# A change to a kernel

A Trainium2 kernel in raw Bass. Each change is traced through the code before it is run; then its result is given, and at the end why.

## The inputs

From the reference program:

~~~python
D_MODEL = 1024
BATCH = 1
SEQ = 512
DEPTH = 2
N_MIXERS = 2
N_RET_LAYERS = (DEPTH + 1) // 2
N_CONV_LAYERS = DEPTH // 2
RET_HEADS = 4
RET_DK = 256
RET_DV = 512
RET_QK = RET_HEADS * RET_DK
RET_V = RET_HEADS * RET_DV
RET_IN = 2 * RET_QK + 2 * RET_V
RET_CHUNK = 128
ROPE_BASE = 10000.0
CONV_WIDTH = 31
MOE_GROUPS = 4
MOE_EXPERTS_PER_GROUP = 8
MOE_EXPERTS = MOE_GROUPS * MOE_EXPERTS_PER_GROUP
MOE_TOPK = 2
MOE_FF = 512
MOE_BLOCK = 128
NORM_EPS = 1e-6
kernel_name = "hybrid_retention_conformer_hmoe"
_drawn_inputs = setup_inputs
def setup_inputs(seed: int = 0) -> dict:
    key = jax.random.key(seed)
    ks = iter(jax.random.split(key, 32))
    D = D_MODEL
    f32 = jnp.float32
    def nrm(shape, scale):
        return jax.random.normal(next(ks), shape, f32) * scale
    x = jax.random.normal(next(ks), (BATCH, SEQ, D), f32)
    offs = jax.random.randint(next(ks), (BATCH, 1), 0, 1024, dtype=jnp.int32)
    positions = (jnp.arange(SEQ, dtype=jnp.int32)[None, :] + offs).astype(jnp.int32)
    return {
        "x": x,
        "positions": positions,
        "norm_mix_g": 1.0 + nrm((DEPTH, D), 0.01),
        "norm_ffn_g": 1.0 + nrm((DEPTH, D), 0.01),
        "ret_w_in": nrm((N_RET_LAYERS, D, RET_IN), D ** -0.5),
        "ret_head_g": 1.0 + nrm((N_RET_LAYERS, RET_V), 0.01),
        "ret_w_out": nrm((N_RET_LAYERS, RET_V, D), RET_V ** -0.5),
        "conv_w_pw1": nrm((N_CONV_LAYERS, D, 2 * D), D ** -0.5),
        "conv_b_pw1": nrm((N_CONV_LAYERS, 2 * D), 0.01),
        "conv_w_dw": nrm((N_CONV_LAYERS, CONV_WIDTH, D), CONV_WIDTH ** -0.5),
        "conv_b_dw": nrm((N_CONV_LAYERS, D), 0.01),
        "conv_ln_g": 1.0 + nrm((N_CONV_LAYERS, D), 0.01),
        "conv_ln_b": nrm((N_CONV_LAYERS, D), 0.01),
        "conv_w_pw2": nrm((N_CONV_LAYERS, D, D), D ** -0.5),
        "conv_b_pw2": nrm((N_CONV_LAYERS, D), 0.01),
        "moe_w_rg": nrm((DEPTH, D, MOE_GROUPS), D ** -0.5),
        "moe_b_rg": nrm((DEPTH, MOE_GROUPS), 0.01),
        "moe_w_re": nrm((DEPTH, D, MOE_EXPERTS), D ** -0.5),
        "moe_b_re": nrm((DEPTH, MOE_EXPERTS), 0.01),
        "moe_w_gate": nrm((DEPTH, MOE_EXPERTS, D, MOE_FF), D ** -0.5),
        "moe_w_up": nrm((DEPTH, MOE_EXPERTS, D, MOE_FF), D ** -0.5),
        "moe_w_down": nrm((DEPTH, MOE_EXPERTS, MOE_FF, D), MOE_FF ** -0.5),
        "final_norm_g": 1.0 + nrm((D,), 0.01),
    }
def setup_inputs(seed=0):
    import zlib
    import numpy as np
    out = dict(_drawn_inputs(seed))
    spreads = {}
    factors = {'ret_head_g': 12.794,
     'conv_b_pw1': 3.908,
     'conv_b_dw': 3.539,
     'conv_ln_g': 33.315,
     'conv_ln_b': 32.31,
     'conv_b_pw2': 21.432,
     'moe_b_rg': 15.118,
     'final_norm_g': 32.057,
     'norm_ffn_g': 5.572,
     'moe_b_re': 4.593}
    for name, (base, spread) in spreads.items():
        noise = np.random.default_rng([zlib.crc32(name.encode()), seed]).standard_normal(out[name].shape)
        drawn = base * np.exp(spread * noise) if base else spread * noise
        out[name] = jnp.asarray(drawn.astype(out[name].dtype))
    for name, factor in factors.items():
        out[name] = (out[name] * factor).astype(out[name].dtype)
    return out
~~~

## The kernel

This version passes the check below. Parts that the changes do not touch are left out, as marked.

~~~python
from contextlib import ExitStack
import numpy as np
import concourse.bass as bass
from concourse import mybir
ALU = mybir.AluOpType
ACT = mybir.ActivationFunctionType
F32 = mybir.dt.float32
F32R = mybir.dt.float32r
I32 = mybir.dt.int32
U32 = mybir.dt.uint32
AX = mybir.AxisListType.X
P = 128
S = 512
D = 1024
NT = S // P
KT = D // P
HEADS, DK, DV = 4, 256, 512
QK, RV = HEADS * DK, HEADS * DV
WIDTH = 31
PAD = WIDTH - 1
# ... lines 21 to 25 left out
BLK = 32
QW = D // 4
GRP = 8
NBLK = 72
# ... lines 30 to 33 left out
NWT = 4
TILES = 8
C_ID, C_TRI, C_ONE, C_IOTA, C_MOD = 0, 128, 256, 384, 456
C_INV, C_QOFF, C_REV4, C_REV32, C_A = 584, 585, 586, 590, 622
C_EYE, NCONST = 630, 662
G_MIX, G_FFN, G_HEAD, B_PW1, B_DW, LN_G, LN_B, W_DW = 0, 16, 32, 48, 64, 72, 80, 88
NPAR = W_DW + KT * WIDTH
DEPTH = 3
# ... lines 42 to 49 left out
class Link:
    def __init__(self, eng, sem):
        self.eng, self.sem, self.n = eng, sem, 0
    def sent(self, ins):
        ins.then_inc(self.sem, 1)
        self.n = self.n + 1
    def wait(self):
        self.eng.wait_ge(self.sem, self.n)
# ... lines 58 to 60 left out
def program(nc, x_in, pos_in, const_in, decay_in, par_in, w_qk, w_v, w_g, w_out, w_pw1, w_pw2, b_pw2,
            w_router, b_router, w_gu0, w_gu1, w_down, g_final, out):
    with ExitStack() as ctx:
        def sb(name, shape, dt=F32):
            return ctx.enter_context(nc.sbuf_tensor(name, shape, dt))
        def sem(name):
            return ctx.enter_context(nc.semaphore(name))
        def sems(name, n):
            return [sem(f"{name}{i}") for i in range(n)]
        def next_tensor():
            return -(-nc.sbuf_base // 32) * 32
        ps = ctx.enter_context(nc.psum_tensor("ps", [P, 8, 512], F32))
        ring_at = next_tensor()
        ring = sb("ring", [P, NSLOT, SLOT])
        x = sb("x", [P, NT, D])
        hT_at = next_tensor()
        hT = sb("hT", [P, KT, S])
        area_a_at = next_tensor()
        area_a = sb("area_a", [P, 4096])
        area_b_at = next_tensor()
        area_b = sb("area_b", [P, KT * (S + PAD)])
        area_c_at = next_tensor()
        area_c = sb("area_c", [P, 6144])
        trig_at = next_tensor()
        trig = sb("trig", [P, 2, S])
        const = sb("const", [P, NCONST])
        par = sb("par", [P, NPAR])
        wr = sb("wr", [P, NL, KT, NG + NE])
        bias_2 = sb("bias_2", [P, D])
        bias_r = sb("bias_r", [P, NL, NG + NE])
        small = sb("small", [P, 64])
        counting = sb("counting", [P, 2, P], F32R)
        cum = sb("cum", [P, NE + 2], I32)
        idx = sb("idx", [P, NBLK], I32)
        idx_s = sb("idx_s", [P, GRP], I32)
        wts = sb("wts", [P, 2, NT])
        pos = sb("pos", [P, 2 * NT])
        both_hot = sb("both_hot", [P, 2 * NT, BLK])
        block_rows = sb("block_rows", [P, NT, BLK])
        hg = sb("hg", [P, QW])
# ... lines 101 to 106 stand in the diff
        hT_hi = over("hT_hi", [P, KT, S], hT_at, 0)
        w_hi = over("w_hi", [P, NWT, 512], ring_at, 4 * SLOT)
        w_lo = over("w_lo", [P, NWT, 512], ring_at, 4 * SLOT + NWT * 512)
        hT_lo = over("hT_lo", [P, KT, S], ring_at, 5 * SLOT)
        oT_hi = over("oT_hi", [P, NT, S], area_a_at, 2048)
        oT_lo = over("oT_lo", [P, NT, S], area_c_at, 2048)
# ... lines 113 to 117 left out
        ones = const[:, C_ONE:C_ONE + P]
        eps = small[:, 0:1]
        ss = small[:, 4:8]
        rt = small[:, 8:12]
        rstd = small[:, 12:16]
        group_exp = small[:, 48:64]
        expert_exp = small[:, 16:20]
        x_rstd, x_rstd2, x_eps, x_ss, x_rt = (small[:, n:n + 4] for n in range(20, 40, 4))
# ... lines 126 to 129 left out
        diag_more = trig[:, :, :].rearrange("p a (m i) -> p (a m) i", i=BLK)
        v = area_b[:, 0:2048].rearrange("p (j s) -> p j s", j=NT)
        sg = area_b[:, 2048:4096].rearrange("p (j s) -> p j s", j=NT)
        uT = area_b[:, :].rearrange("p (c s) -> p c s", c=KT)
        qT = area_c[:, 0:1024].rearrange("p (d s) -> p d s", d=2)
        kT = area_c[:, 1024:2048].rearrange("p (d s) -> p d s", d=2)
        tmp = area_c[:, 2048:4096].rearrange("p (d s) -> p d s", d=4)
        ang, turns, low, wrap = (tmp[:, n, :] for n in range(4))
        sin, cos = trig[:, 0, :], trig[:, 1, :]
        decay = area_c[:, 4096:6144].rearrange("p (h s) -> p h s", h=HEADS)
# ... lines 140 to 146 stand in the diff
                 hT[:, 0:4, :].rearrange("p k s -> p (k s)"), hT[:, 4:8, :].rearrange("p k s -> p (k s)")]
        room = area_c[:, route_at:route_at + GRP * QW]
        logitsT = area_c[0:NG + NE, route_at:route_at + S]
# ... lines 150 to 159 left out
        count, blocks, upto = room[:, 1832:1864].bitcast(I32), room[:, 1864:1896], room[:, 1896:1928]
        places = [ring[:, n, :] for n in range(NSLOT)] + \
            [area_c[:, 0:SLOT], area_b[:, 0:SLOT], hT[:, :, :].rearrange("p k s -> p (k s)")]
# ... lines 163 to 168 stand in the diff
        decay_loaded = sem("decay_loaded")
        par_loaded = sem("par_loaded")
        router_loaded = sem("router_loaded")
        pos_loaded = sem("pos_loaded")
        gfin_loaded = sem("gfin_loaded")
        y_loaded = [sems(f"y_loaded{l}_", NT) for l in range(NL)]
        out_stored = sem("out_stored")
        dve_link = sem("dve_link")
        act_link = sem("act_link")
        root_ready = sem("root_ready")
        x_root_ready, x_scale_ready = sem("x_root_ready"), sem("x_scale_ready")
        xn_ready = sem("xn_ready")
        hT_mm = sem("hT_mm")
        hT_even = sem("hT_even")
        hT_odd = sem("hT_odd")
        hi_ready, lo_ready, tile_used = sem("hi_ready"), sem("lo_ready"), sem("tile_used")
        hThi_ready, hTlo_ready, oTlo_ready = sem("hThi_ready"), sem("hTlo_ready"), sem("oTlo_ready")
        combined = sem("combined")
        trig_arg = sem("trig_arg")
        trig_ready = sem("trig_ready")
        sc_mm, pv_mm, tr_mm = (sem(n) for n in ("sc_mm", "pv_mm", "tr_mm"))
        rot_ready, sT_ready, on_ready, x_added = (
            sem(n) for n in ("rot_ready", "sT_ready", "on_ready", "x_added"))
# ... lines 192 to 202 stand in the diff
            return sems(name, NL)
        wts_ready, rstd_ready, logitT_ready, logitT_mm, logit_mm, exp_arg, exp_ready, onehot_ready, rank_mm, cum_ready, spread_ready, idx_mm, idx_ready = (
            both(n) for n in ("wts_ready", "rstd_ready", "logitT_ready", "logitT_mm", "logit_mm", "exp_arg", "exp_ready", "onehot_ready", "rank_mm", "cum_ready",
# ... lines 206 to 221 left out
        pw1_tiles = 4 * TILES
        def diagonal(c, n):
            return diag[:, c, n, :] if n < DIAGS else diag_more[:, (n - DIAGS) * KT + c, :]
        def tile_column(output, k):
            return (k % 4) * D + (k // 4) * 512 if output else k * 512
# ... lines 227 to 229 left out
        def _(sp):
# ... lines 231 to 237 left out
            sp.dma_start(area_b[:, 0:S].bitcast(I32), pos_in.partition_broadcast(P)).then_inc(pos_loaded, 16)
# ... lines 239 to 255 left out
            def first_experts(l, tiles):
                sources = [(w_gu0, 0), (w_gu1, 0), (w_down, 0), (w_gu0, 1), (w_gu1, 1), (w_down, 1)]
                for s, (w, e) in enumerate(sources):
                    if s < 4:
                        sp.wait_ge(lo_ready, tiles[s])
                    elif s == 4:
                        sp.wait_ge(tile_used, NWT + tiles[4])
                    load_slot(s, w[l, e])
            first_experts(0, [ret_tiles - n * TILES for n in (3, 2, 1, 0, 0)])
            for l in range(NL):
# ... lines 266 to 310 left out
                if l == 0:
                    for n in range(2):
                        sp.wait_ge(lo_ready, ret_tiles + (n + 1) * TILES)
                        load_slot(n, w_pw2[n])
# ... lines 315 to 320 stand in the diff
                    load_slot(6, w_gu0[1, 2])
                    load_slot(7, w_gu1[1, 2])
                    sp.wait_ge(lo_ready, split + TILES)
# ... lines 324 to 326 left out
                    sp.wait_ge(tile_used, NWT + split + 2 * TILES)
# ... lines 328 to 334 left out
        def _(pool):
# ... lines 336 to 339 left out
            with pool.Fori(0, HEADS) as h:
                for s in range(4):
                    for k in range(TILES):
                        split_lo(4 * TILES * h + (s * TILES + k), k % NWT, s, tile_column(s == 3, k))
            scatter_bound = pool.to_reg(8 * S - 1)
            for l in range(NL):
                def scatter(b):
                    pool.indirect_dma_start(
                        y_dram[l], bass.IndirectOffsetOnAxis(ap=idx_s[:, b:b + 1].bitcast(U32), axis=0),
                        y_out[:, b, :], None, bounds_check=scatter_bound, oob_is_err=False) \
# ... lines 350 to 362 stand in the diff
                total = pool.value_load(cum[0:1, NE:NE + 1], min_val=NE, max_val=NBLK - GRP)
                steps = pool.value_load(cum[0:1, NE + 1:NE + 2], min_val=NE // GRP - 1, max_val=NBLK // GRP - 2)
                with pool.Fori(0, steps) as g:
# ... lines 366 to 387 left out
        def _(act):
            link = Link(act, act_link)
            def norm_roots(n, x_ready):
                for i in range(NT):
                    x_ready(i)
                    link.done(nc.scalar.activation(xn[:, i, :], x[:, i, :], ACT.Square, accum_out=ss[:, i:i + 1]))
                    nc.scalar.activation(rt[:, i:i + 1], ss[:, i:i + 1], ACT.Sqrt, bias=eps,
                                         scale=1.0 / D).then_inc(root_ready, 1)
# ... lines 396 to 398 left out
            def norm_hi(n, m, gain):
                for k in range(KT):
                    act.wait_ge(hT_mm, KT * n + k + 1)
                    nc.scalar.activation(hT_hi[:, k, :], ps[:, k, :], ACT.Copy,
                                         scale=par[:, gain + k:gain + k + 1]).then_inc(hThi_ready, 1)
# ... lines 404 to 431 left out
            act.dma_start(par[:, :], par_in).then_inc(par_loaded, 16)
            act.wait_ge(par_loaded, 16)
            norm_hi(0, 0, G_MIX)
            for h in range(HEADS):
# ... lines 436 to 441 left out
                if h == 0:
                    for i in range(NT):
                        act.wait_ge(x_loaded[i], 16)
                        link.sent(nc.scalar.activation(xn[:, i, :], x[:, i, :], ACT.Square,
# ... lines 446 to 448 left out
                    nc.scalar.activation(x_rt, x_ss, ACT.Sqrt, bias=eps, scale=1.0 / D).then_inc(x_root_ready, 1)
                split(0, NWT, TILES)
# ... lines 451 to 456 left out
                split(2, 0, NWT)
                act.wait_ge(tile_used, 4 * TILES * h + (2 * TILES + NWT))
                if h == 0:
                    act.wait_ge(x_scale_ready, 1)
                for i in range(NT):
                    nc.scalar.activation(v[:, i, :], ps[:, B + i, :], ACT.Copy, scale=x_rstd2[:, i:i + 1]) \
                        .then_inc(v_ready, 1)
                split(2, NWT, TILES)
                act.wait_ge(slot_loaded[3], 16 * h + 16)
                split(3, 0, NWT)
                act.wait_ge(tile_used, 4 * TILES * h + (3 * TILES + NWT))
                for i in range(NT):
                    nc.scalar.activation(sg[:, i, :], ps[:, A + i, :], ACT.Silu, scale=x_rstd[:, i:i + 1]) \
                        .then_inc(sg_ready, 1)
                for i in range(NT):
                    act.wait_ge(pv_mm, 4 * h + (i + 1))
                    nc.scalar.activation(squares[:, i, :], ps[:, B + i, :], ACT.Square,
                                         accum_out=ss[:, i:i + 1]).then_inc(act_head, 1)
                    act.wait_ge(act_head, 4 * h + (i + 1))
                    nc.scalar.activation(rt[:, i:i + 1], ss[:, i:i + 1], ACT.Sqrt, bias=x_eps[:, i:i + 1],
                                         scale=1.0 / DV).then_inc(oroot_ready, 1)
                for f in range(NT):
                    act.wait_ge(tr_mm, 4 * h + (f + 1))
                    nc.scalar.activation(oT_hi[:, f, :], ps[:, A + f, :], ACT.Copy,
                                         scale=par[:, 4 * h + G_HEAD + f:4 * h + G_HEAD + f + 1]).then_inc(oT_ready, 1)
                split(3, NWT, TILES)
            turned_x(1)
# ... lines 484 to 489 stand in the diff
                for n in range(first, last):
                    if n % TILES == 0:
                        s = n // TILES % 4
                        act.wait_ge(slot_loaded[s], expert_base(1, s) - in_conv[s] + (16 if n < pw1_tiles else 32))
                    split_hi(ret_tiles + n, n % NWT, n // TILES % 4, tile_column(False, n % TILES))
            split_conv(0, TILES)
            for j in range(4):
                split_conv((j + 1) * TILES, (j + 1) * TILES + NWT)
                act.wait_ge(tile_used, ret_tiles + (j + 1) * TILES + NWT)
                for c in (2 * j, 2 * j + 1):
                    if c >= 2:
                        act.wait_ge(u_ready, c - 1)
                    nc.scalar.activation(sig[:, c % 2, :], ps[:, 4 * (j % 2) + 2 + c % 2, :], ACT.Sigmoid,
# ... lines 503 to 518 stand in the diff
                                     scale=par[:, LN_G + k:LN_G + k + 1]).then_inc(zh_ready, 1)
                act.wait_ge(zh_ready, k + 1)
                nc.scalar.copy(hT_hi[:, k, :], z[:, k, :]).then_inc(hThi_ready, 1)
            split_conv(pw1_tiles + NWT, pw1_tiles + 2 * TILES)
# ... lines 523 to 526 left out
            norm_roots(3, lambda i: act.wait_ge(combined, NT + i + 1))
        @block.tensor
        def _(pe):
# ... lines 530 to 536 left out
            def turn_x(added, count):
                for k in range(KT):
                    for i in range(NT):
                        if k == 0:
                            pe.wait_ge(added, count - NT)
                        elif k == KT // 2:
                            pe.wait_ge(added, count - NT + i + 1)
                        last = nc.tensor.transpose(ps[:, k, i * P:(i + 1) * P], x[:, i, k * P:(k + 1) * P], ident)
                    last.then_inc(hT_mm, 1)
            def stay_awake(bank, times):
                for _ in range(times):
                    nc.tensor.matmul(ps[:, bank, :], ident, const[:, 0:512], start=True, stop=True)
# ... lines 549 to 552 left out
            def product(number, bank, weights_stand, operand=None, begin=True, last=True, tiles=range(TILES),
                        split=None, turned=None, done=None):
                tokens = operand or (hT_hi, hT_lo)
                for k in tiles:
                    w = (w_hi[:, k % NWT, :], w_lo[:, k % NWT, :])
# ... lines 558 to 622 left out
            def one_block(l, t, turn, s_gu0, s_gu1, s_down):
# ... lines 624 to 626 left out
                for n, (s, done) in enumerate(((s_gu0, gu_half), (s_gu1, gu_mm))):
                    pe.wait_ge(slot_loaded[s], 16 * turn + (expert_base(l, s) + 16))
                    for k in range(KT // 2):
                        for g in range(4):
                            last = nc.tensor.matmul(ps[32 * g:32 * g + 32, 2, 0:256], hgT[:, n * (KT // 2) + k, :],
                                                    gate_up[n][:, k, :, g * P:(g + 1) * P],
                                                    start=(n == 0 and k == 0), stop=(n == 1 and k == KT // 2 - 1),
                                                    tile_position=(0, 32 * g))
# ... lines 635 to 647 left out
            def experts(l):
                with pe.Fori(0, LOOPED // DEPTH) as turn:
                    for n in range(DEPTH):
                        slots = slots_of[n]
                        first = pe.value_load(cum[0:1, bass.ds(DEPTH * turn + n, 1)], min_val=0, max_val=NBLK - 2)
# ... lines 653 to 655 left out
                for e in range(LOOPED, NE):
                    first = pe.value_load(cum[0:1, e:e + 1], min_val=0, max_val=NBLK - 2)
# ... lines 658 to 660 left out
            pe.sem_inc(tile_used, NWT)
# ... lines 662 to 670 left out
            stay_awake(0, 4)
            with pe.Fori(0, HEADS // 2) as pair:
                for odd in range(2):
# ... lines 674 to 682 left out
                    for j in range(NT):
                        pe.wait_ge(v_ready, 4 * h + (j + 1))
                        for d in range(2):
                            last = nc.tensor.matmul(ps[:, B + j, 0:S - j * P], kT[:, d, j * P:(j + 1) * P],
                                                    qT[:, d, j * P:S], start=(d == 0), stop=(d == 1))
# ... lines 688 to 704 left out
                    for n, at in enumerate((B, A)):
                        if n:
                            pe.wait_ge(oTlo_ready, 4 * h + 4)
                        product(tile(3), at, False, operand=(oT_hi, oT_lo), tiles=range(4 * n, 4 * n + 4),
                                turned=(4 * h if n == 0 else None))
# ... lines 710 to 715 stand in the diff
            stay_awake(0, 2)
            for j in range(4):
# ... lines 718 to 728 stand in the diff
                        for r in range(4):
                            rows, cols = square(r, c)
# ... lines 731 to 753 stand in the diff
            for n in range(2):
                product(lambda k: ret_tiles + pw1_tiles + n * TILES + k, 4 * n, False, split=(2 * KT, 0),
                        done=pw2_mm)
            turn_x(x2_added, 2 * NT)
            route(1)
            experts(1)
        @block.vector
        def _(dve):
            link = Link(dve, dve_link)
            V = nc.vector
            def scale_norm(n, tiles=range(NT)):
                for i in tiles:
                    dve.wait_ge(root_ready, 4 * (n - 1) + i + 1)
                    link.done(V.reciprocal(rstd[:, i:i + 1], rt[:, i:i + 1]))
                    if n < 4:
                        V.tensor_scalar(xn[:, i, :], x[:, i, :], rstd[:, i:i + 1], None, ALU.mult) \
                            .then_inc(xn_ready, 1)
                    else:
                        V.scalar_tensor_tensor(out=xn[:, i, :], in0=x[:, i, :], scalar=rstd[:, i:i + 1],
                                               in1=gfin[:, :], op0=ALU.mult, op1=ALU.mult).then_inc(xn_ready, 1)
# ... lines 774 to 780 left out
            def norm_lo(n, m, gain):
                for k in range(KT):
                    dve.wait_ge(hThi_ready, KT * m + k + 1)
                    V.scalar_tensor_tensor(out=hT_lo[:, k, :], in0=ps[:, k, :], scalar=par[:, gain + k:gain + k + 1],
                                           in1=hT_hi[:, k, :].bitcast(F32), op0=ALU.mult, op1=ALU.subtract) \
                        .then_inc(hTlo_ready, 1)
            def first_max(l, scores, best, rev, n, oh, ready=None):
                shape = [P, NT, n]
                link.done(V.tensor_tensor(eq[:, :, 0:n], scores, best.unsqueeze(2).to_broadcast(shape), ALU.is_equal))
                link.done(V.tensor_tensor(eq[:, :, 0:n], eq[:, :, 0:n], rev.unsqueeze(1).to_broadcast(shape), ALU.mult))
                link.done(V.tensor_reduce(pick[:, :], eq[:, :, 0:n], AX, ALU.max))
                ins = V.tensor_tensor(oh, eq[:, :, 0:n], pick[:, :].unsqueeze(2).to_broadcast(shape), ALU.is_equal)
                if ready is None:
                    link.done(ins)
                else:
                    ins.then_inc(ready, 1)
            def know_rows(l, t):
                first = isinstance(t, int) and t == 0
# ... lines 799 to 808 left out
                V.tensor_scalar(pos[:, :], pos[:, :], -float(BLK), None, ALU.add).then_inc(hot_step[l], 1)
            def turned_block(l, t, gain):
                dve.wait_ge(t1_mm[l], t + 1)
                for c in range(2):
                    ins = V.tensor_tensor(
# ... lines 814 to 823 left out
            def route(l, gain):
# ... lines 825 to 872 left out
                V.scalar_tensor_tensor(out=pos[:, :], in0=base[:, :], scalar=float(BLK), in1=rank[:, :],
                                       op0=ALU.mult, op1=ALU.add).then_inc(hot_step[l], 1)
# ... lines 875 to 898 left out
                V.tensor_scalar(idx[:, :], table, 4.0, const[:, C_QOFF:C_QOFF + 1],
                                ALU.mult, ALU.add).then_inc(idx_ready[l], 1)
# ... lines 901 to 906 left out
                V.tensor_tensor(wts[:, 1, :], wts[:, 0, :], expert_exp, ALU.mult).then_inc(wts_ready[l], 1)
            def expert_blocks(l, gain):
                total = dve.value_load(cum[0:1, NE:NE + 1], min_val=NE, max_val=NBLK - 1)
                with dve.Fori(0, total) as t:
                    dve.wait_ge(silu_ready[l], t + 1)
                    V.tensor_tensor(a_e[:, :], sg_e[:, :], ps[:, 2, P:2 * P], ALU.mult).then_inc(act_ready[l], 1)
# ... lines 913 to 916 left out
            def combine(l, n):
                dve.wait_ge(wts_ready[l], 1)
                for i in range(NT):
                    dve.wait_ge(y_loaded[l][i], 16)
                    for k in range(2):
                        ins = V.scalar_tensor_tensor(out=x[:, i, :], in0=ytile[i][:, k * D:(k + 1) * D],
# ... lines 923 to 926 left out
                    ins.then_inc(combined, 1)
# ... lines 928 to 930 left out
            V.memset(small[:, 0:4], EPS).then_inc(pad_zero, 1)
# ... lines 932 to 951 left out
            V.tensor_tensor(x_rstd2, x_rstd, x_rstd, ALU.mult).then_inc(x_scale_ready, 1)
# ... lines 953 to 960 left out
            with dve.Fori(0, HEADS // 2) as pair:
                for odd in range(2):
                    h, A, B = 2 * pair + odd, *banks_of[odd]
                    for n, dst in enumerate((qT, kT)):
                        lo, hi = ps[:, A + 2 * n, :], ps[:, A + 2 * n + 1, :]
                        if n == 0:
                            dve.wait_ge(tile_used, 4 * TILES * h + (TILES + NWT))
                        if n == 1:
                            dve.wait_ge(rot_ready, 4 * h + 2)
                        V.tensor_tensor(tmp[:, 0, :], lo, cos, ALU.mult)
                        V.tensor_tensor(tmp[:, 1, :], hi, sin, ALU.mult)
                        V.tensor_tensor(tmp[:, 2, :], lo, sin, ALU.mult)
                        V.tensor_tensor(tmp[:, 3, :], hi, cos, ALU.mult).then_inc(dve_head, 1)
                        dve.wait_ge(dve_head, 2 * h + (n + 1))
                        V.tensor_tensor(dst[:, 0, :], tmp[:, 0, :], tmp[:, 1, :], ALU.subtract).then_inc(rot_ready, 1)
                        V.tensor_tensor(dst[:, 1, :], tmp[:, 2, :], tmp[:, 3, :], ALU.add).then_inc(rot_ready, 1)
                    for j in range(NT):
                        dve.wait_ge(sc_mm, 4 * h + (j + 1))
                        V.tensor_tensor(sT[:, j, j * P:S], ps[:, B + j, 0:S - j * P],
                                        decay[:, bass.ds(h, 1), 0:S - j * P].rearrange("p a s -> p (a s)"),
                                        ALU.mult).then_inc(sT_ready, 1)
                    for i in range(NT):
# ... lines 983 to 986 left out
                        V.scalar_tensor_tensor(out=sg[:, i, :], in0=ps[:, B + i, :], scalar=rstd[:, i:i + 1],
                                               in1=sg[:, i, :], op0=ALU.mult, op1=ALU.mult).then_inc(on_ready, 1)
                    for f in range(NT):
                        dve.wait_ge(oT_ready, 4 * h + (f + 1))
                        V.scalar_tensor_tensor(out=oT_lo[:, f, :], in0=ps[:, A + f, :],
                                               scalar=par[:, bass.ds(4 * h + (G_HEAD + f), 1)],
                                               in1=oT_hi[:, f, :].bitcast(F32), op0=ALU.mult, op1=ALU.subtract) \
                            .then_inc(oTlo_ready, 1)
                    for m in range(8):
                        i, n = m % 4, m // 4
                        if i == 0:
                            dve.wait_ge(tile_used, 4 * TILES * h + (3 * TILES + 4 * (n + 1) + NWT))
                        V.tensor_tensor(x[:, i, n * 512:(n + 1) * 512], x[:, i, n * 512:(n + 1) * 512], ps[:, (A if n else B) + i, :],
                                        ALU.add).then_inc(x_added, 1)
# ... lines 1001 to 1003 left out
            route(0, G_FFN)
            expert_blocks(0, G_FFN)
            combine(0, 2)
# ... lines 1007 to 1012 stand in the diff
                    at = W_DW + c * WIDTH + HELD[c // 4] + n
                    many = min(DIAGS, WIDTH - HELD[c // 4] - n)
                    dst = diag_more[:, c::KT, :][:, 0:many, :] if n else diag[:, c, 0:many, :]
                    V.tensor_tensor(dst, const[:, C_EYE:C_EYE + BLK].unsqueeze(1).to_broadcast([P, many, BLK]),
                                    par[:, at:at + many].unsqueeze(2).to_broadcast([P, many, BLK]),
                                    ALU.mult).then_inc(diag_ready, 1)
            link.wait()
            def glu(j):
                for c in (2 * j, 2 * j + 1):
                    dve.wait_ge(sig_ready, c + 1)
                    V.scalar_tensor_tensor(out=uT[:, c, PAD:PAD + S], in0=ps[:, 4 * (j % 2) + c % 2, :],
                                           scalar=par[:, B_PW1 + c:B_PW1 + c + 1], in1=sig[:, c % 2, :],
                                           op0=ALU.add, op1=ALU.mult).then_inc(u_ready, 1)
            glu(0)
            taps = steps = 0
            for m in range(ROUNDS):
                for pair in range(2):
                    if m == 1:
                        dve.wait_ge(u_ready, 6 + 2 * pair)
                    last = [0, 0]
                    for k in range(HELD[m]):
                        for c in (2 * pair, 2 * pair + 1):
# ... lines 1035 to 1037 left out
                            if steps in (1, 1 + 2 * HELD[0]):
                                dve.wait_ge(u_ready, 2 + 2 * pair)
                            at = W_DW + (4 * m + c) * WIDTH + k
                            if k == 0:
                                ins = V.tensor_scalar(held[m][:, c, :], uT[:, 4 * m + c, 0:S], par[:, at:at + 1], None,
                                                      ALU.mult)
                            else:
                                dve.wait_ge(dve_conv, last[c % 2])
                                ins = V.scalar_tensor_tensor(out=held[m][:, c, :], in0=uT[:, 4 * m + c, k:k + S],
                                                             scalar=par[:, at:at + 1], in1=held[m][:, c, :],
                                                             op0=ALU.mult, op1=ALU.add)
                            if k == HELD[m] - 1:
                                ins.then_inc(held_ready, 1)
                            else:
                                ins.then_inc(dve_conv, 1)
                                taps = taps + 1
                                last[c % 2] = taps
# ... lines 1055 to 1070 stand in the diff
            for k in range(KT):
                dve.wait_ge(hThi_ready, 2 * KT + k + 1)
                V.tensor_tensor(hT_lo[:, k, :], z[:, k, :], hT_hi[:, k, :].bitcast(F32), ALU.subtract) \
# ... lines 1074 to 1076 left out
            for n in range(2):
                for i in range(NT):
                    if i < 3:
                        dve.wait_ge(pw2_mm, 3 * n + i + 1)
                    else:
                        dve.wait_ge(tile_used, NWT + ret_tiles + pw1_tiles + (n + 1) * TILES)
                    V.tensor_tensor(x[:, i, n * 512:(n + 1) * 512], x[:, i, n * 512:(n + 1) * 512],
                                    ps[:, 4 * n + i, :], ALU.add).then_inc(x2_added, 1)
# ... lines 1085 to 1092 left out
def shape_constants():
# ... lines 1094 to 1099 left out
    c[:, C_MOD:C_MOD + P] = p % BLK
    c[:, C_INV] = np.float32(10000.0) ** (-np.arange(P, dtype=np.float32) / np.float32(P))
    c[:, C_QOFF] = p // BLK - 4
    c[:, C_EYE:C_EYE + BLK] = p[:, None] % BLK == np.arange(BLK)[None, :]
# ... lines 1104 to 1113 left out
def kernel(**inputs):
# ... lines 1115 to 1123 left out
    par = np.concatenate([columns(a["norm_mix_g"]), columns(a["norm_ffn_g"]), columns(a["ret_head_g"]),
# ... lines 1125 to 1130 left out
    def tiled(w):
        rows, cols = w.shape[2:]
# ... lines 1133 to 1156 left out
~~~

## The check

Each version is built for the chip and then run in the instruction-level simulator with its race detector on. The run must end, and the outputs must be finite and agree with the reference within bounds. A version can fail by a data race, a semaphore race, a deadlock, NaN or inf, wrong values, a read of memory that it has not written, or a refusal by the build. The simulator fills memory that was never written with NaN and refuses most reads of bytes that still belong to an earlier tile. The race detector takes semaphore waits and drains, with what follows from them, as order. Queue order serves between TensorE's matmuls and transposes, except in the row-tile case below; on another engine it does not order a compute instruction's write after an earlier compute instruction's read, whatever the distance. It also counts as data races, when nothing orders them, two engines on one PSUM bank and 32-partition quadrant, reads included; two matmuls from different row tiles of one tiling mode into one bank and quadrant; and two Pool instructions in which different Q7 cores both read or both write the same 16 partitions, the cores being counted from each operand's start partition. A wait on an engine's compute instruction covers its earlier compute instructions. Most reads of SBUF or PSUM bytes last written under another tensor's name are refused, padding included.

## Change 1, to the kernel above

~~~diff
--- before.py
+++ after.py
@@ -101,6 +101,7 @@
         hgT = sb("hgT", [P, KT, BLK])
         sg_e = sb("sg_e", [P, P])
         a_e = sb("a_e", [P, P])
+        bias_dw = sb("bias_dw", [P, KT])
         aT_e = sb("aT_e", [P, P])
         def over(name, shape, under, words):
             return nc.alloc_sbuf_tensor_at(name, shape, F32R, offset=under + 4 * words)
@@ -140,7 +141,9 @@
         z = area_c[:, 0:4096].rearrange("p (c s) -> p c s", c=KT)
         sig = area_c[:, 4096:5120].rearrange("p (b s) -> p b s", b=2)
         ln_root, ln_scale = sig[:, 0, :], sig[:, 1, :]
-        z_sum = area_c[:, 5120:5632]
+        tap_sums = sig[:, 0, 0:P]
+        means, square_sums = area_c[:, 5120:5632], area_c[:, 5632:6144]
+        bias_mean = small[:, 40:41]
         held = [z[:, 4:8, :], ring[:, 2, 0:2048].rearrange("p (c s) -> p c s", c=4)]
         z_squares = area_a[:, :].rearrange("p (c s) -> p c s", c=KT)
         ytile = [area_a[:, 0:2048], area_a[:, 2048:4096],
@@ -163,6 +166,9 @@
         gfin = trig[:, :, :].rearrange("p a s -> p (a s)")
         y_out = area_c[:, 4096:4096 + GRP * QW].rearrange("p (b c) -> p b c", b=GRP)
         y_dram = [nc.dram_tensor(f"y_dram{l}", [8 * S, QW], F32, kind="Internal").ap() for l in range(NL)]
+        tap_dram = nc.dram_tensor("tap_dram", [WIDTH * (PAD + S + 1)], F32, kind="Internal").ap()
+        tap_rows = tap_dram[0:WIDTH * (PAD + S)].rearrange("(k t) -> k t", t=PAD + S)
+        tap_slanted = tap_dram.rearrange("(k t) -> k t", t=PAD + S + 1)[:, 0:S]
         slot_loaded = sems("slot_loaded", 3 * DEPTH)
         x_loaded = sems("x_loaded", NT)
         const_loaded = sem("const_loaded")
@@ -192,11 +198,11 @@
         v_ready, sg_ready, oroot_ready, oT_ready = (
             sem(n) for n in ("v_ready", "sg_ready", "oroot_ready", "oT_ready"))
         act_head, dve_head, dve_norm = sem("act_head"), sem("dve_head"), sem("dve_norm")
-        diag_ready, held_ready, conv_mm, zv_ready, z_summed = (
-            sem(n) for n in ("diag_ready", "held_ready", "conv_mm", "zv_ready", "z_summed"))
-        sig_ready, u_ready, z_ready, mean_mm, centred, squared, var_mm, lnroot_ready, zn_ready, \
+        diag_ready, held_ready, conv_mm, zv_ready, bias_mm, bias_ready, tap_mm, taps_summed, taps_stored, taps_loaded, square_mm, squares_ready, squared_v = (
+            sem(n) for n in ("diag_ready", "held_ready", "conv_mm", "zv_ready", "bias_mm", "bias_ready", "tap_mm", "taps_summed", "taps_stored", "taps_loaded", "square_mm", "squares_ready", "squared_v"))
+        sig_ready, u_ready, z_ready, squared, var_mm, lnroot_ready, zn_ready, \
             zh_ready, pw2_mm, x2_added, pad_zero, dve_conv = (
-                sem(n) for n in ("sig_ready", "u_ready", "z_ready", "mean_mm", "centred", "squared", "var_mm",
+                sem(n) for n in ("sig_ready", "u_ready", "z_ready", "squared", "var_mm",
                                  "lnroot_ready", "zn_ready", "zh_ready", "pw2_mm", "x2_added", "pad_zero",
                                  "dve_conv"))
         def both(name):
@@ -315,6 +321,14 @@
                     split = ret_tiles + pw1_tiles
                     sp.wait_ge(lo_ready, split)
                     load_slot(3, w_gu0[1, 1])
+                    sp.wait_ge(taps_summed, 1)
+                    sp.dma_start(tap_rows[:, 0:PAD], uT[0:WIDTH, 0, 0:PAD]).then_inc(taps_stored, 16)
+                    for q in range(4):
+                        sp.dma_start(tap_rows[:, PAD + q * P:PAD + (q + 1) * P],
+                                     tap_sums[BLK * q:BLK * q + WIDTH, :]).then_inc(taps_stored, 16)
+                    sp.wait_ge(taps_stored, 16 * 5)
+                    for r in range(4):
+                        sp.dma_start(means[BLK * r:BLK * r + WIDTH, :], tap_slanted).then_inc(taps_loaded, 16)
                     sp.wait_ge(conv_mm, ROUNDS)
                     load_slot(2, w_down[1, 0])
                     sp.wait_ge(hTlo_ready, 3 * KT)
@@ -350,13 +364,6 @@
                         .then_inc((scattered_lo if b < GRP // 2 else scattered_hi)[l], 16)
                 if l == 1:
                     for n in range(pw1_tiles + 2 * TILES):
-                        if n == pw1_tiles + NWT:
-                            pool.wait_ge(z_ready, 2)
-                            nc.gpsimd.tensor_tensor(z_sum, z[:, 0, :], z[:, 1, :], ALU.add).then_inc(z_summed, 1)
-                            for c in (2, 3):
-                                pool.wait_ge(z_ready, c + 1)
-                                pool.wait_ge(z_summed, c - 1)
-                                nc.gpsimd.tensor_tensor(z_sum, z_sum, z[:, c, :], ALU.add).then_inc(z_summed, 1)
                         split_lo(ret_tiles + n, n % NWT, n // TILES % 4, tile_column(False, n % TILES))
                 pool.wait_ge(idx_ready[l], 1)
                 pool.sem_inc(y_free[l], GRP)
@@ -484,6 +491,8 @@
             norm_roots(0, lambda i: act.wait_ge(x_added, 8 * HEADS + 8))
             expert_norm(0)
             expert_blocks(0)
+            act.wait_ge(bias_mm, 1)
+            nc.scalar.activation(bias_mean, ps[:, 0, 0:1], ACT.Copy, scale=-1.0 / D).then_inc(bias_ready, 1)
             norm_roots(1, lambda i: act.wait_ge(combined, i + 1))
             norm_hi(2, 1, G_MIX + KT)
             def split_conv(first, last):
@@ -503,16 +512,23 @@
                                          bias=par[:, B_PW1 + KT + c:B_PW1 + KT + c + 1]).then_inc(sig_ready, 1)
                 if j < 3:
                     split_conv((j + 1) * TILES + NWT, (j + 2) * TILES)
-            for first, n in ((0, 4), (4, 2)):
-                act.wait_ge(conv_mm, first // 4 + 1)
-                for c in range(first, first + n):
-                    nc.scalar.activation(z[:, c, :], ps[:, c, :], ACT.Identity,
-                                         bias=par[:, B_DW + c:B_DW + c + 1]).then_inc(z_ready, 1)
-            for c in range(KT):
-                act.wait_ge(centred, c + 1)
+            act.wait_ge(tap_mm, 1)
+            nc.scalar.activation(tap_sums, ps[:, 4, 0:P], ACT.Copy, scale=-1.0 / D).then_inc(taps_summed, 1)
+            act.wait_ge(conv_mm, 1)
+            for c in range(4):
+                nc.scalar.activation(z[:, c, :], ps[:, c, :], ACT.Identity,
+                                     bias=bias_dw[:, c:c + 1]).then_inc(z_ready, 1)
+            for c in range(4):
+                act.wait_ge(z_ready, c + 1)
                 nc.scalar.activation(z_squares[:, c, :], z[:, c, :], ACT.Square).then_inc(squared, 1)
+            act.wait_ge(square_mm, 1)
+            nc.scalar.activation(square_sums, ps[:, 0, :], ACT.Copy, scale=1.0 / BLK).then_inc(squares_ready, 1)
+            act.wait_ge(conv_mm, 2)
+            for c in (4, 5, 6):
+                nc.scalar.activation(z_squares[:, c, :], ps[:, c, :], ACT.Square,
+                                     bias=bias_dw[:, c:c + 1]).then_inc(squared, 1)
             act.wait_ge(var_mm, 1)
-            nc.scalar.activation(ln_root, ps[:, 3, :], ACT.Sqrt, bias=eps, scale=1.0 / D).then_inc(lnroot_ready, 1)
+            nc.scalar.activation(ln_root, ps[:, 1, :], ACT.Sqrt, bias=eps, scale=1.0 / D).then_inc(lnroot_ready, 1)
             for k in range(KT):
                 act.wait_ge(zn_ready, k + 1)
                 nc.scalar.activation(z[:, k, :], z[:, k, :], ACT.Silu, bias=par[:, LN_B + k:LN_B + k + 1],
@@ -710,6 +726,12 @@
             turn_x(x_added, 8 * HEADS + 8)
             route(0)
             experts(0)
+            pe.wait_ge(combined, 1)
+            for c in range(KT):
+                last = nc.tensor.matmul(ps[:, 0, 0:1], ones, par[:, B_DW + c:B_DW + c + 1], start=(c == 0),
+                                        stop=(c == KT - 1))
+            last.then_inc(bias_mm, 1)
+            pe.wait_ge(bias_ready, 1)
             turn_norm(2)
             pe.wait_ge(hThi_ready, KT + 1)
             pe.wait_ge(hTlo_ready, KT + 1)
@@ -718,11 +740,37 @@
                 if j >= 2:
                     pe.wait_ge(u_ready, 2 * j - 2)
                 product(lambda k: ret_tiles + j * TILES + k, 4 * (j % 2), True, split=(KT, 4))
+            def sum_taps():
+                for c in range(KT):
+                    for q in range(4):
+                        last = nc.tensor.matmul(ps[BLK * q:BLK * q + WIDTH, 4, 0:P],
+                                                par[:, W_DW + c * WIDTH:W_DW + (c + 1) * WIDTH],
+                                                uT[:, c, PAD + q * P:PAD + (q + 1) * P],
+                                                start=(c == 0), stop=(c == KT - 1), tile_position=(0, BLK * q))
+                last.then_inc(tap_mm, 1)
+            def subtract_mean(m, stop):
+                pe.wait_ge(taps_loaded, 16 * 4)
+                for r in range(4):
+                    rows = slice(BLK * r, BLK * r + WIDTH)
+                    last = nc.tensor.matmul(ps[:, 4 * m + r, :], ones[rows, :], means[rows, :], start=False,
+                                            stop=stop, tile_position=(BLK * r, 0))
+                return last
             def square(r, c):
                 return slice(32 * r, 32 * r + 32), slice(32 * c, 32 * c + 32)
             for m in range(ROUNDS):
                 pe.wait_ge(u_ready, (6, 8)[m])
                 for n in range(WIDTH - HELD[m]):
+                    if m == 0 and n == 8:
+                        pe.wait_ge(u_ready, KT)
+                        sum_taps()
+                    if m == 1 and n == 4:
+                        subtract_mean(0, True).then_inc(conv_mm, 1)
+                    if m == 1 and n == 13:
+                        pe.wait_ge(squared, 4)
+                        for c in range(4):
+                            last = nc.tensor.matmul(ps[BLK * c:BLK * c + BLK, 0, :], ones[:, 0:BLK], z_squares[:, c, :],
+                                                    start=True, stop=True, tile_position=(0, BLK * c))
+                        last.then_inc(square_mm, 1)
                     if n == 0 or n == DIAGS:
                         pe.wait_ge(diag_ready, KT if n == 0 else KT + 4)
                     for c in range(4):
@@ -731,23 +779,21 @@
                             nc.tensor.matmul(ps[cols, 4 * m + r, :], diagonal(4 * m + c, n)[rows, :],
                                              uT[rows, 4 * m + c, HELD[m] + n:HELD[m] + n + S],
                                              start=(n == 0), stop=False, tile_position=(32 * r, 32 * c))
+                if m == 1:
+                    subtract_mean(1, False)
+                    pe.wait_ge(squares_ready, 1)
+                    nc.tensor.matmul(ps[:, 1, :], ones, square_sums, start=True, stop=False)
                 pe.wait_ge(held_ready, 4 * m + 4)
                 for c in range(4):
                     for r in range(4):
                         rows, cols = square(r, c)
                         last = nc.tensor.matmul(ps[cols, 4 * m + r, :], const[rows, C_EYE:C_EYE + BLK],
-                                                held[m][rows, c, :], start=False, stop=True,
+                                                held[m][rows, c, :], start=False, stop=(m == 1),
                                                 tile_position=(32 * r, 32 * c))
-                last.then_inc(conv_mm, 1)
-            parts = ((z_sum, z_summed, 3), (z[:, 4, :], z_ready, 5), (z[:, 6, :], zv_ready, 1),
-                     (z[:, 5, :], z_ready, 6), (z[:, 7, :], zv_ready, 2))
-            for n, (part, ready, count) in enumerate(parts):
+            last.then_inc(conv_mm, 1)
+            for c, ready, count in ((4, squared, 5), (7, squared_v, 1), (5, squared, 6), (6, squared, 7)):
                 pe.wait_ge(ready, count)
-                last = nc.tensor.matmul(ps[:, 2, :], ones, part, start=(n == 0), stop=(n == len(parts) - 1))
-            last.then_inc(mean_mm, 1)
-            for c in range(KT):
-                pe.wait_ge(squared, c + 1)
-                last = nc.tensor.matmul(ps[:, 3, :], ones, z_squares[:, c, :], start=(c == 0), stop=(c == KT - 1))
+                last = nc.tensor.matmul(ps[:, 1, :], ones, z_squares[:, c, :], start=False, stop=(c == 6))
             last.then_inc(var_mm, 1)
             pe.wait_ge(u_ready, KT)
             stay_awake(4, 5)
@@ -1007,6 +1053,8 @@
             norm_lo(2, 1, G_MIX + KT)
             for i in range(NT):
                 link.sent(V.tensor_tensor(x[:, i, :], x[:, i, :], bias_2[:, :], ALU.add))
+            dve.wait_ge(bias_ready, 1)
+            link.sent(V.tensor_scalar(bias_dw[:, :], par[:, B_DW:B_DW + KT], bias_mean, None, ALU.add))
             link.sent(V.memset(uT[:, :, 0:PAD], 0.0))
             for n, lot in ((0, range(KT)), (DIAGS, range(4, KT))):
                 for c in lot:
@@ -1055,16 +1103,16 @@
                 if m == 0:
                     glu(3)
             dve.wait_ge(conv_mm, ROUNDS)
-            for c in (6, 7):
-                V.tensor_scalar(z[:, c, :], ps[:, c, :], par[:, B_DW + c:B_DW + c + 1], None, ALU.add) \
-                    .then_inc(zv_ready, 1)
-            dve.wait_ge(mean_mm, 1)
-            for c in range(KT):
-                V.scalar_tensor_tensor(out=z[:, c, :], in0=ps[:, 2, :], scalar=-1.0 / D, in1=z[:, c, :],
-                                       op0=ALU.mult, op1=ALU.add).then_inc(centred, 1)
+            for c in (7, 4, 5, 6):
+                V.tensor_scalar(z[:, c, :], ps[:, c, :], bias_dw[:, c:c + 1], None, ALU.add).then_inc(zv_ready, 1)
+                if c == 7:
+                    dve.wait_ge(zv_ready, 1)
+                    V.tensor_tensor(z_squares[:, c, :], z[:, c, :], z[:, c, :], ALU.mult).then_inc(squared_v, 1)
             dve.wait_ge(lnroot_ready, 1)
             link.done(V.reciprocal(ln_scale, ln_root))
+            dve.wait_ge(zv_ready, 4)
             def scale_z(k):
+                dve.wait_ge(z_ready, min(k + 1, 4))
                 V.tensor_tensor(z[:, k, :], z[:, k, :], ln_scale, ALU.mult).then_inc(zn_ready, 1)
             scale_z(0)
             scale_z(1)
~~~

### Trace

1. The hunks in order.
- Allocation: `bias_dw` [P, 8] in SBUF.
- Views: `z_sum` goes. `tap_sums` is area_c 4096:4224, `means` 5120:5632, `square_sums` 5632:6144, `bias_mean` is small column 40.
- DRAM: `tap_dram`, 31*543 = 16833 words, with views `tap_rows` (pitch 542) and `tap_slanted` (pitch 543).
- Semaphores: `z_summed`, `mean_mm` and `centred` go; bias, tap and square ones come.
- SP: stores the tap sums to DRAM and loads them back slanted four times.
- Pool: loses the `z_sum` adds.
- ACT: bias mean from bank 0, tap sums from bank 4, z 0..3, their squares, `square_sums` from bank 0, squares of banks 4, 5, 6, root from bank 1.
- PE: bias matmuls into bank 0, `sum_taps` into bank 4, `subtract_mean`, square sums into bank 0, variance into bank 1.
- DVE: computes `bias_dw`; after the convolution it copies banks 7, 4, 5, 6 into z and squares z[7].

2. Bias mean. PE waits `combined` 1, runs eight matmuls into bank 0 and increments `bias_mm`. ACT reads bank 0 and sends `bias_ready`. PE waits for it before `turn_norm(2)`, and DVE before `bias_dw`. `x_rt` ends at column 40 and `group_exp` starts at 48, so column 40 is free of the printed views. Does PE wait for something that needs PE? `combined` comes from DVE and needs only layer 0's y, so no cycle shows here.

3. DRAM bounds. `tap_rows` covers 31*542 = 16802 words: columns 0:30 come from zero padding, and 30:542 from four stores of 128. `tap_slanted` row 30 ends at 30*543 + 511 = 16801, the last written word. Element (k, t) is row k, column k+t, which is the sum for `uT[..., k+t]`. SP waits for 80 = 5*16 before loading. Shape, values and order hold.

4. `tap_sums` overlays sig buffer 0. DVE's `glu(3)` reads that buffer. PE waits `u_ready` KT at round 0, n = 8, before `sum_taps`, and ACT writes only after `tap_mm`. Closed. The matmuls write partitions 0..30 of each quadrant, while ACT reads all 128. Partition 31 holds old finite pw1 output in bank 4, and the store takes only 31 rows.

5. Bank 4 between the rounds. `sum_taps` ends with `tap_mm`, and ACT then runs `nc.scalar.activation(tap_sums, ps[:, 4, 0:P], ...)` with increment `taps_summed`. Round 1 writes `ps[cols, 4 * m + r, :]`; at m = 1, r = 0 that is bank 4, from n = 0 with start=True. Which wait orders that write after ACT's read? PE passes these after `sum_taps`:
- `held_ready` 4, sent by DVE after its round 0 taps, with no wait on ACT's tap activation;
- `u_ready` 8, already met at n = 8;
- `diag_ready` KT or KT + 4, sent by DVE before `glu(0)`.
`taps_loaded` would order it, but `subtract_mean(0, True)` waits for it only at m = 1, n = 4. The matmuls of n = 0..3 precede that. Nothing printed on PE waits for `taps_summed`. In time, ACT probably finishes during the rest of round 0, but that is no order. This is an unordered ACT read and PE write of one bank on all quadrants.

6. Row tiles. `subtract_mean` uses row tile r into bank 4m + r, the same row tile that the diagonal matmuls use there. `sum_taps` spans all rows and varies only the column tile. No bank gets two row tiles of one mode.

7. Squares of z 0..3. ACT waits `conv_mm` 1, sent at round 1, n = 4, after round 0's held matmuls and the mean. It writes z 0..3, which do not overlap `held[0]` = z 4..7. `z_squares` 0..3 are area_a 0:2048. Does `diag` lie there? Its definition is left out, so that stays open. PE waits `squared` 4 before writing bank 0, which covers ACT's reads of banks 0..3. ACT reads bank 0, and `squares_ready` precedes the bank 1 matmul. Each group's 32 rows repeat one sum and the scale 1/32 removes the factor, so values are right.

8. Tail of the convolution. PE's last increment makes `conv_mm` 2. ACT has `act.wait_ge(conv_mm, 2)` and then squares `ps[:, c, :]` for c = 4, 5, 6. DVE has `dve.wait_ge(conv_mm, ROUNDS)` and then `for c in (7, 4, 5, 6)` reads `ps[:, c, :]`. First access: ACT bank 4, DVE bank 7, apart. Next: DVE waits only on its own `zv_ready` 1, squares z[7], then reads bank 4; ACT reads 4, 5, 6 in turn. Does any semaphore put one engine's bank 4 read after the other's? ACT waits on nothing from DVE here, and DVE waits on nothing from ACT until `lnroot_ready`, after all its copies. So ACT and DVE read banks 4, 5 and 6 unordered. The Trainium skill's PSUM page says that two engines on one bank and quadrant collide, reads against reads included. The staggered order 7, 4, 5, 6 makes overlap less likely and orders nothing.

9. Is `stay_awake(4, 5)` still safe? PE waits `squared` 5, `squared_v` 1, `squared` 6 and 7, then `u_ready` KT, and writes bank 4. ACT's read of bank 4 is covered by `squared`. `squared_v` 1 covers only DVE's work up to the z[7] square; its bank 4 copy comes later, signalled by `zv_ready` 2. The removed `parts` tuple held PE's waits on `zv_ready`, and none remains. PE may therefore overwrite bank 4 while DVE still has to read it.

10. Other places. `load_slot(2, ...)` waits `conv_mm` ROUNDS, still the end of round 1, so `held[1]` is safe. `ln_root` overwrites `tap_sums` only after `var_mm`, which follows `taps_loaded`. SP waits for `taps_summed` after all pw1 tiles are split, so no loop of waits shows. Operands are legal: F32 ACT and DVE reads of PSUM, and no Pool access to PSUM.

11. Weighing. Three bank conflicts stand: ACT's tap read of bank 4 against round 1's first matmuls, ACT against DVE on banks 4 to 6, and DVE's bank 4 copy against `stay_awake`. The first is met earliest, and none has a semaphore path in the printed lines. The race detector, which takes waits and drains and what follows from them as order, should report a data race. No deadlock, NaN or build refusal was found ahead of it.

Verdict before the run: it fails with a data race (chance of passing: 4 in 100).

### Result

The version failed with a data race.

~~~text
PsumBankConflict: PSUM bank conflict (core 0): PE WRITE(ps) and the earlier Activation READ(ps) both use PSUM bank 4, partitions 0-31, and nothing orders them: the earlier instruction is Activation instruction #441 and engine PE is only synchronized with Activation instructions through #440.
Prior Instruction I-1620 : ACT Activation wait:S[tap_mm]>=1 out=[dt.float32@area_c_set+4096:[[6144, 128], [1, 128]]] in=[dt.float32@ps_set+2048:[[4096, 128], [1, 128]], 0, -0.0009765625, 0] func=ActivationFunctionType.Copy  update:S[taps_summed]++1
Current Instruction I-4538 :  PE Matmult wait:S[diag_ready]>=8 out=[dt.float32@ps_set+2048:[[4096, 32], [1, 512]]] in=[dt.float32@area_b_set+2181:[[4336, 32], [1, 512]], dt.float32@area_a_set+2048:[[4096, 32], [1, 32]]] start_tensor_calc=True stop_tensor_calc=False tile_size=(32, 32) tile_position=(0, 0) 
~~~

## Trying a fix

Step 5 found this fault. Activation #441, I-1620, is the `tap_sums` copy out of bank 4. I-4538 is round 1's first diagonal matmul, with `diag_ready` 8, and PE knows Activation only through #440. Steps 8 and 9 name the same slip on banks 4 to 6 and at `stay_awake(4, 5)`.

~~~diff
--- before.py
+++ after.py
@@ -764,4 +764,6 @@
                         pe.wait_ge(u_ready, KT)
                         sum_taps()
+                    if m == 1 and n == 0:
+                        pe.wait_ge(taps_summed, 1)
                     if m == 1 and n == 4:
                         subtract_mean(0, True).then_inc(conv_mm, 1)
@@ -797,4 +799,5 @@
             last.then_inc(var_mm, 1)
             pe.wait_ge(u_ready, KT)
+            pe.wait_ge(zv_ready, 2)
             stay_awake(4, 5)
             for n in range(2):
@@ -1105,4 +1108,6 @@
             dve.wait_ge(conv_mm, ROUNDS)
             for c in (7, 4, 5, 6):
+                if c < 7:
+                    dve.wait_ge(squared, c + 1)
                 V.tensor_scalar(z[:, c, :], ps[:, c, :], bias_dw[:, c:c + 1], None, ALU.add).then_inc(zv_ready, 1)
                 if c == 7:
~~~

PE now enters round 1 after ACT's tap read. DVE reads banks 4, 5 and 6 after `squared` 5, 6 and 7, and PE overwrites bank 4 after `zv_ready` 2, DVE's copy of it. No wait closes a cycle: ACT's squares need only `conv_mm` 2, and DVE squares z[7] first. The counts fit the increments. What remains is a left-out use of small column 40 or of the area_c words, which likely does not exist. Chance of passing: 87 in 100.

The patched version passed the check.

The patched version passed, though it was not run on a chip. The patch cures the fault at `taps_summed`; the `squared` and `zv_ready` waits were not tested alone, so the run does not prove them. Under them DVE copies each of banks 4 to 6 only after ACT's read of that same bank, and PE starts `stay_awake(4, 5)` only after DVE's copy of bank 4. The guess about left-out uses met no failure.

## Why change 1 failed

The deciding rule, in the check and on the Trainium skill's PSUM page, is that two engines on one bank and quadrant need an order, reads included. Before the change nothing read bank 4 between `glu(3)` and round 1, and `u_ready` 8 covered that read. In the tail ACT read banks 4 and 5 and DVE 6 and 7, and PE waited for `z_ready` 5 before `stay_awake(4, 5)`.

On a chip an overlap would raise `PSUM_COLLISION` and corrupt the read. The rest of round 0 lies between the two accesses, so whether they ever overlap is unclear.

The trace in hindsight. The verdict before the run was right. Step 5 decided it: it named ACT's bank 4 tap read, the round 1 write at m = 1, r = 0, and `taps_loaded` arriving only at n = 4. Recounted: 31*543 = 16833, 30*543 + 511 = 16801 and 31*542 = 16802 all hold. Steps 8 and 9 named two further conflicts; the failing run did not reach them, and the patched version orders both. Step 7 left `diag` open because its definition is omitted. The message puts chunk 4's diagonals at `area_a_set+2048`, so chunks 0 to 3 likely fill words 0 to 2047. Only round 0 uses those, and it ends before `conv_mm` 1, so the squares of z 0..3 are likely safe there.

To carry over. When a change borrows a PSUM bank for a side result between two accumulation rounds, find a wait on the reusing engine that cannot pass until the read is over, directly or through other engines, and check that it stands before the first reuse. A DMA wait some taps later comes too late.
